# A change to a kernel

A Trainium2 kernel in raw Bass. Each change is traced through the code before it is run; then its result is given, and at the end why.

## The inputs

From the reference program:

~~~python
D_MODEL = 2048
BATCH = 1
SEQ = 256
DEPTH = 1
DEC_BATCH = 8
DEC_SEQ = 1
PAST_LEN = 2048
PAGE_SIZE = 128
HEAD_DIM = 128
N_HEADS = D_MODEL // HEAD_DIM
N_HEADS_SB = N_HEADS // 4
N_HEADS_MEM = 4
N_HEADS_DIL = N_HEADS - N_HEADS_SB - N_HEADS_MEM
W_DIL = N_HEADS_DIL * HEAD_DIM
W_SB = N_HEADS_SB * HEAD_DIM
W_MEM = N_HEADS_MEM * HEAD_DIM
PROJ_W = 3 * W_DIL + 3 * W_SB + W_MEM
DIL_PATTERNS = ((128, 1), (512, 4), (2048, 16))
WIN_MAX = max(w for w, _ in DIL_PATTERNS)
N_MEM = 256
D_FF = ((8 * D_MODEL // 3 + 255) // 256) * 256
ROPE_THETA = 10000.0
RMS_EPS = 1e-6
HALF_STEP = 0.5
Q_BLOCK = 128
ATTN_SCALE = HEAD_DIM ** -0.5
SB_BIAS_INIT = -6.0
POOL_NUM, POOL_DEN = 5, 4
kernel_name = 'hymba_dilated_stickbreak_memory_decoder_step'
~~~

The reference program's inputs, by name, type and shape:

~~~text
x_prompt: float32 [1, 256, 2048]
x_sample: float32 [8, 1, 2048]
mem_prompt: float32 [1, 256, 2048]
cache_win_k: float32 [1, 8, 2048, 8, 128]
cache_win_v: float32 [1, 8, 2048, 8, 128]
cache_sb_k: float32 [1, 160, 128, 4, 128]
cache_sb_v: float32 [1, 160, 128, 4, 128]
cache_mem_k: float32 [1, 8, 256, 4, 128]
cache_mem_v: float32 [1, 8, 256, 4, 128]
page_table: int32 [8, 16]
g_ffn1_pre: float32 [1, 2048]
w_ffn1_gu: float32 [1, 2048, 11264]
w_ffn1_down: float32 [1, 5632, 2048]
g_ffn1_post: float32 [1, 2048]
g_mix_pre: float32 [1, 2048]
w_in: float32 [1, 2048, 5120]
sb_bias: float32 [1, 4]
g_mem: float32 [1, 2048]
w_mem_kv: float32 [1, 2048, 1024]
g_out_a: float32 [1, 1024]
g_out_b: float32 [1, 512]
g_out_m: float32 [1, 512]
w_out: float32 [1, 2048, 2048]
g_mix_post: float32 [1, 2048]
g_ffn2_pre: float32 [1, 2048]
w_ffn2_gu: float32 [1, 2048, 11264]
w_ffn2_down: float32 [1, 5632, 2048]
g_ffn2_post: float32 [1, 2048]
~~~

## The kernel

This version passes the check below. Parts that the changes do not touch are left out, as marked.

~~~python
from contextlib import ExitStack
import numpy as np
import concourse.bass as bass
from concourse import mybir
F32 = mybir.dt.float32
F32R = mybir.dt.float32r
I32 = mybir.dt.int32
ACT = mybir.ActivationFunctionType
ALU = mybir.AluOpType
AX = mybir.AxisListType
P = 128
D_MODEL = 2048
SEQ = 256
DEC = 8
TOK = SEQ + DEC
# ... lines 16 to 18 left out
PAST = 2048
PAGE = 128
PAGES = PAST // PAGE
HD = 128
H_WIN, H_SB, H_MEM = 8, 4, 4
HEADS = H_WIN + H_SB + H_MEM
# ... lines 25 to 31 left out
AHEAD = 3
# ... lines 33 to 39 left out
IN_GROUPS = [0, 1, 6, 9, 2, 3, 7, 4, 5, 8]
KB, VA = 8, 12
# ... lines 42 to 63 stand in the diff
def decoder_step(nc, x_prompt, x_sample, mem_prompt, win_k, win_v, sb_k, sb_v, mem_k, mem_v, page_table,
                 gains, w_gu, w_down, w_in, sb_bias, w_mem_kv, w_out, consts, outs):
    (y_prompt, y_sample, nwk_p, nwv_p, nsk_p, nsv_p, nmk_p, nmv_p, nwk_s, nwv_s, nsk_s, nsv_s) = outs
    with ExitStack() as ctx:
        def sb(name, shape, dt=F32, where=ctx):
            return where.enter_context(nc.sbuf_tensor(name, shape, dt))
        def sem(name):
# ... lines 71 to 87 stand in the diff
        G = sb("G", [P, P])
        ident = sb("ident", [P, P])
        ones = sb("ones", [P, P])
        tri = sb("tri", [P, P])
        cosT = sb("cosT", [P, TOK])
        sinT = sb("sinT", [P, TOK])
# ... lines 94 to 99 stand in the diff
        pages = sb("pages", [1, DEC * PAGES], I32)
        root = sb("root", [P, TOK])
# ... lines 102 to 105 left out
        with ExitStack() as part:
            xh = sb("xh", [P, KT, TOK], F32R, part)
            xl = sb("xl", [P, KT, TOK], F32R, part)
# ... lines 109 to 117 stand in the diff
        xh_space = sb("xh_space", [P, 2 * KT * TOK])
        with ExitStack() as part:
            x_rows = sb("x_rows", [P, 2, D_MODEL], F32, part)
        with ExitStack() as part:
# ... lines 122 to 148 left out
        with ExitStack() as part:
            q_rows = sb("q_rows", [P, D_MODEL], F32, part)
        with ExitStack() as part:
            sm = sb("sm", [P, 2, 2, SEQ], F32, part)
# ... lines 153 to 166 stand in the diff
        first_loaded, const_loaded, rows_loaded, mem_loaded = sem("first_loaded"), sem("const_loaded"), sem("rows_loaded"), sem("mem_loaded")
        eps_ready = sem("eps_ready")
# ... lines 169 to 192 left out
        v_loaded = [sem(f"v_loaded{i}") for i in range(V_SLOTS)]
        x_parked, x_back, kv_scaled, sample_sq = (sem(n) for n in ("x_parked", "x_back", "kv_scaled", "sample_sq"))
        UPDATES = ["mix", "ffn2", "end"]
        y_scaled = {s: sem(f"y_scaled_{s}") for s in UPDATES}
# ... lines 197 to 206 stand in the diff
        s_soft, s_spent, s_rem, s_arg, s_weight = (
            sem(n) for n in ("s_soft", "s_spent", "s_rem", "s_arg", "s_weight"))
# ... lines 209 to 212 left out
        scored, s_free, a_made, e_made, p_made, b_done, c_made, pt_made, o_done, o_read = (
            sem(n) for n in ("scored", "s_free", "a_made", "e_made", "p_made", "b_done", "c_made", "pt_made",
# ... lines 215 to 220 left out
            return 2 * chunk
        def is_sb(h):
# ... lines 223 to 228 stand in the diff
            return t[:].rearrange("p (a t) -> p a t", a=1).to_broadcast([P, n, TOK])
        def take_rows(eng, r):
# ... lines 231 to 234 left out
            if r % 2 == 0:
                eng.activation(dst, src, ACT.Copy).then_inc(y_rows_made[0], 1)
# ... lines 237 to 240 left out
        def _(sp):
            def load_const(tile, src):
                sp.dma_start(tile, src).then_inc(const_loaded, 16)
            def load_chunk(n, slot, src, first=False):
                if not first:
                    sp.wait_ge(lo_made, 2 * n - 6)
                sp.dma_start(raw[:, slot], src).then_inc(w_loaded[slot], 16)
            for tile, src in ((gain_rows, gains), (ident, consts["ident"]), (ones, consts["ones"])):
                sp.dma_start(tile[:], src).then_inc(first_loaded, 16)
            for t in range(2):
                sp.dma_start(mem_rows[:, t], mem_prompt[0, P * t:P * t + P]).then_inc(mem_loaded, 16)
# ... lines 252 to 254 left out
            for t in range(2):
                sp.dma_start(x_rows[:, t], x_prompt[0, P * t:P * t + P]).then_inc(rows_loaded, 16)
            sp.dma_start(xs_rows[:], x_sample[:, 0]).then_inc(rows_loaded, 16)
            load_const(tri[:], consts["tri"])
            load_const(cosT[:], consts["cos"])
            load_const(sinT[:], consts["sin"])
# ... lines 261 to 266 stand in the diff
                load_chunk(n, n % 4, wmem[:, 4 * (n - 4):4 * (n - 4) + 4, 512:1024])
            def ffn(l, base):
# ... lines 269 to 288 left out
            def load_in(n):
                g, c = divmod(n, 4)
                if n < 40:
                    src, col = win_, IN_GROUPS[g]
                else:
                    src, col = wout, g - 10
                load_chunk(CH_IN + n, c, src[:, 4 * c:4 * c + 4, 512 * col:512 * col + 512])
            def load_tile(b, k, dst, done, pool, window, memory):
# ... lines 297 to 302 left out
                elif k < TILES_B - 1:
                    at, step, n = WIN_PARTS[k - PAGES // 2]
                    src = window[0][bass.ds(b, 1)][:, at:at + step * (n - 1) + 1:step]
                    sp.dma_start(dst[0:n], src.rearrange("a p h d -> p (a h d)")).then_inc(done, 32)
                else:
                    src = memory[0][bass.ds(b, 1)].rearrange("a (t p) h d -> p (a t) (h d)", p=P)
                    sp.dma_start(dst.rearrange("p (t n) -> p t n", t=2), src).then_inc(done, 32)
            def load_queries(b, head, n, s):
                sp.dma_start(q_rows[:, HD * head:HD * (head + n)],
                             q_scratch[b:b + 1, HD * head:HD * (head + n)].to_broadcast([P, HD * n])
                             ).then_inc(s, 16)
            for n in range(12):
                load_in(n)
# ... lines 316 to 322 stand in the diff
            for k in range(K_SLOTS):
                load_tile(0, k, k_cache[:, k], k_loaded[k], sb_k, win_k, mem_k)
            for n in range(16, 16 + 6):
                load_in(n)
            sp.wait_ge(q_stored, 16)
            n = 16 + 6
            for b in range(DEC):
                for k in range(TILES_B):
                    if k == 0:
                        sp.wait_ge(k_used, b * TILES_B + PAGES // 2)
                        load_queries(b, H_WIN, H_SB, q_loaded[0])
                    if k == PAGES // 2:
                        sp.wait_ge(k_used, b * TILES_B + TILES_B)
                        load_queries(b, H_WIN + H_SB, H_MEM, q_loaded[1])
                        load_queries(b, 0, H_WIN, q_loaded[1])
                    if b > 0 or k >= K_SLOTS:
                        sp.wait_ge(k_used, (b + 1) * TILES_B + k - K_SLOTS + 1)
                        load_tile(b, k, k_cache[:, k % K_SLOTS], k_loaded[k % K_SLOTS], sb_k, win_k, mem_k)
                    if k % 4 == 3 and n < 42:
# ... lines 342 to 362 stand in the diff
                load_in(n)
            ffn(1, CH_FFN2)
            for r in range(12):
                t, q = r % 3, r // 3
                sp.wait_ge(y_rows_made[r % 2], r // 2 + 1)
# ... lines 368 to 371 left out
                sp.dma_start(dst, src[:, 512 * q:512 * q + 512]).then_inc(y_stored, 16)
            sp.wait_ge(y_stored, 16 * 12)
        @block.tensor
        def _(pe):
            def unit(v, slot, rh, rl, k0, bank, width, first, last, done=None, guard=None):
                pe.wait_ge(lo_made, v + 1)
                for j in range(4):
# ... lines 379 to 381 left out
                    for kk in range(2):
# ... lines 383 to 386 left out
                        mm = pe.matmul(out, w_lo, rh(k0 + kk), start=False, stop=last and kk == 1)
# ... lines 388 to 390 left out
            def group(v, width, bank, done, guard, ready=None):
# ... lines 392 to 403 left out
            for k in range(KT):
                if k >= 4:
                    pe.wait_ge(turn_read, k - 3)
                for t in range(2):
                    mm = pe.transpose(ps[k % 4][:, P * t:P * t + P], mem_rows[:, t, P * k:P * k + P], ident[:])
# ... lines 409 to 426 left out
            for i, src in enumerate((memkT, memvT)):
                for t in range(2):
                    for h in range(H_MEM):
                        mm = pe.transpose(ps[2 * i + t][:, P * h:P * h + P], src[:, h, P * t:P * t + P], ident[:])
# ... lines 431 to 489 left out
            for b in range(4):
                for h in range(4):
                    mm = pe.transpose(ps[4 + b][0:DEC, HD * h:HD * h + HD], qT[:, 4 * b + h, SEQ:TOK], ident[:])
# ... lines 493 to 500 left out
            for r in range(18):
# ... lines 502 to 504 left out
                for h in range(4):
                    src = kv[:, 4 * grp + h]
                    if t < 2:
                        mm = pe.transpose(out[:, HD * h:HD * h + HD], src[:, P * t:P * t + P], ident[:])
                    else:
                        mm = pe.transpose(out[0:DEC, HD * h:HD * h + HD], src[:, SEQ:TOK], ident[:])
                mm.then_inc(kv_turned, 1)
            pe.wait_ge(new_prod, 2)
            pe.matmul(ps[6][:, 0:64], ones[:], small[:, 0, 0:64], start=True, stop=True).then_inc(new_score, 1)
            pe.wait_ge(s_spent, 1)
            pe.matmul(ps[5][:], tri[:], spent[:], start=True, stop=False, skip_group_check=True)
            pe.wait_ge(pages_summed, 5)
            page = DEC * H_SB
            pe.matmul(ps[5][:, 0:512 - page], ones[:], soft[:, page:512], start=False, stop=True,
# ... lines 519 to 527 stand in the diff
                if i >= 2:
                    pe.wait_ge(s_free if i - 2 < H_WIN + H_SB else e_made, i - 1)
                if H_WIN <= h < H_WIN + H_SB:
                    for t in range(2):
                        mm = pe.matmul(ps[bank][:, SEQ * t:SEQ * t + SEQ],
                                       kv[:, KB + h - H_WIN, P * t:P * t + P], qT[:, h, 0:SEQ],
                                       start=True, stop=True)
                else:
                    keys = kv[:, h, 0:SEQ] if h < H_WIN else memkT[:, h - H_WIN - H_SB]
                    for t in range(2):
                        mm = pe.matmul(ps[bank][:, SEQ * t:SEQ * t + SEQ], qT[:, h, P * t:P * t + P], keys,
                                       start=True, stop=True)
                mm.then_inc(scored, 1)
            def turn(i):
                h, bank = i, 2 + i % 2
# ... lines 543 to 545 left out
                if H_WIN <= h < H_WIN + H_SB:
# ... lines 547 to 549 left out
                    mm = pe.matmul(out[:, SEQ:512], tri[:], spent[:, SEQ:512], start=True, stop=True)
                else:
                    for kt in range(2):
                        for qt in range(2):
                            mm = pe.transpose(ps[bank][:, SEQ * kt + P * qt:SEQ * kt + P * qt + P],
                                              sm[:, i % 2, qt, P * kt:P * kt + P], ident[:])
                mm.then_inc(c_made, 1)
            def weigh(i):
# ... lines 558 to 561 left out
                for kt in range(2):
                    if h < H_WIN + H_SB:
                        val = v_rows[:, kt, HD * h:HD * h + HD]
                    else:
                        at = HD * (h - H_WIN - H_SB)
                        val = memv[:, kt, at:at + HD]
                    mm = pe.matmul(ps[4][:, 0:SEQ], val, pT[:, i % 2, kt], start=kt == 0, stop=kt == 1)
                mm.then_inc(o_done, 1)
            pe.wait_ge(kv_rows_made, 18)
            score(0)
            score(1)
# ... lines 573 to 610 stand in the diff
            u_out = unit_of(CH_OUT)
            for g in range(4):
                def guard(j):
                    if g == 0:
                        pe.wait_ge(o_read, HEADS)
# ... lines 616 to 624 left out
            for r in range(12):
# ... lines 626 to 630 left out
                for k in range(4):
                    src = xT[:, 4 * q + k]
                    if t < 2:
                        mm = pe.transpose(ps[r % 8][:, P * k:P * k + P], src[:, P * t:P * t + P], ident[:])
                    else:
                        mm = pe.transpose(ps[r % 8][0:DEC, P * k:P * k + P], src[:, SEQ:TOK], ident[:])
                mm.then_inc(y_turned, 1)
        @block.scalar
        def _(act):
# ... lines 640 to 690 left out
            def ffn(l, base, name, ready, ready_n, gain, before):
# ... lines 692 to 713 left out
                with act.Fori(0, (FF_STEPS - 1) // 2) as pair:
                    i = pair * 2 + 1
                    for a in range(2):
                        at = u0 - 8 + 24 * a + AHEAD
# ... lines 718 to 772 left out
            for r in range(18):
                grp, t = r // 3, r % 3
                act.wait_ge(kv_turned, r + 1)
                if grp < 3 or t == 2:
                    slot = used % 2
                    if used >= 2:
                        act.wait_ge(rows_stored[slot], 16 * (used // 2))
                    n = P if t < 2 else DEC
                    act.activation(rows[0:n, slot], ps[r % 4][0:n, :], ACT.Copy).then_inc(kv_rows_made, 1)
# ... lines 782 to 785 left out
            def softplus_neg(first):
                act.wait_ge(act_step, first)
                act.activation(soft[:], zt[:], ACT.Abs).then_inc(act_step, 1)
                act.wait_ge(act_step, first + 1)
                act.activation(soft[:], soft[:], ACT.Exp, scale=-1.0).then_inc(act_step, 1)
                act.wait_ge(act_step, first + 2)
                act.activation(soft[:], soft[:], ACT.Ln, bias=1.0).then_inc(s_soft, 1)
            act.wait_ge(z_kept, 3 * DEC)
            act.wait_ge(new_prod, 2)
            zv = zt[:].rearrange("p (g b h) -> p g b h", g=PAGES, b=DEC)
            for h in range(H_SB):
                act.activation(zv[:, :, :, h], zsb[:, :, :, h], ACT.Identity, scale=SCALE, bias=bias[:, h:h + 1]
# ... lines 798 to 804 stand in the diff
            act.activation(zsb[:].rearrange("p g b h -> p (g b h)"), low[:], ACT.Exp).then_inc(s_weight, 1)
# ... lines 806 to 834 left out
            def turned_weights(i):
                par = i % 2
                if is_sb(i):
# ... lines 838 to 840 left out
                    act.activation(pT[:, par].rearrange("p t q -> p (t q)"), low[:], ACT.Exp
                                   ).then_inc(s_weight, 1)
# ... lines 843 to 846 left out
                act.activation(pT[:, par].rearrange("p t q -> p (t q)"), ps[2 + par][:], ACT.Copy
                               ).then_inc(pt_made, 1)
            def take_output(i):
# ... lines 850 to 894 stand in the diff
            for i, (name, n) in enumerate((("out_a", W_WIN), ("out_b", W_SB), ("out_m", W_MEM))):
# ... lines 896 to 900 left out
            for slot in range(2):
                act.wait_ge(rows_stored[slot], 16 * 6)
# ... lines 903 to 919 left out
        def _(dve):
# ... lines 921 to 992 left out
            def ffn(l, base, name, gain, post_gain, then, bring_in=None):
# ... lines 994 to 1035 left out
                with dve.Fori(0, (FF_STEPS - 1) // 2) as pair:
                    i = pair * 2 + 1
                    for a in range(2):
                        at = u0 - 8 + 24 * a
# ... lines 1040 to 1068 left out
            def take_projection(g, a, dst, at):
                for j in range(4):
                    block_ready(j, in_done, g + a, g * 8 + (u_in + 8 * a + 7))
                    dve.tensor_tensor(dst[:, bass.ds(at + j, 1)].rearrange("p a t -> p (a t)"),
                                      ps[4 * a + j][:, 0:TOK], r_pre[:], ALU.mult).then_inc(in_read, 1)
# ... lines 1074 to 1082 left out
            def rope(x):
                step(dve.tensor_copy(swap[0:64], x[64:128]))
                step(dve.tensor_copy(swap[64:128], x[0:64]))
                settle()
                step(dve.tensor_tensor(swap[:], swap[:], over_heads(sinT, 8), ALU.mult))
# ... lines 1088 to 1094 stand in the diff
            dve.wait_ge(k_used, TILES_B)
            def sequence(b):
                dve.wait_ge(q_loaded[0], b * 16 + 16)
                for k in range(TILES_B):
                    slot = k % K_SLOTS
                    if k == PAGES // 2:
                        dve.wait_ge(q_loaded[1], b * 32 + 32)
                    dve.wait_ge(k_loaded[slot], b * (32 * TILES_B // K_SLOTS) + 32 * (k // K_SLOTS + 1))
# ... lines 1103 to 1114 left out
                    else:
                        for t in range(2):
                            for h in range(H_MEM):
                                ins = dot(P, 512 * t + HD * h, H_WIN + H_SB + h, 88 + 4 * t + h)
                    ins.then_inc(k_used, 1)
# ... lines 1120 to 1128 stand in the diff
                sequence(b)
            dve.wait_ge(kv_scaled, H_WIN)
            rope(kv[:, 0:H_WIN])
            with dve.Fori(DEC // 2, DEC) as b:
                sequence(b)
            dve.wait_ge(kv_scaled, 24)
            dve.wait_ge(roped, 2)
            dve.tensor_copy(per_head(small[:, 5, 0:64], H_WIN), heads_first(kv[:, VA:VA + H_WIN, SEQ:TOK])
# ... lines 1137 to 1145 stand in the diff
                                     ).then_inc(s_spent, 1)
            step(dve.scalar_tensor_tensor(out=low[:], in0=zt[:], scalar=0.0, in1=soft[:], op0=ALU.min,
                                          op1=ALU.subtract))
# ... lines 1149 to 1159 left out
                cur, other = other, cur
            dve.wait_ge(new_score, 1)
# ... lines 1162 to 1177 stand in the diff
            dve.wait_ge(den_done, 1)
            step(dve.scalar_tensor_tensor(out=small[:, 4, 0:64], in0=small[:, 3, 0:64], scalar=3.0,
                                          in1=ps[4][:, 0:64], op0=ALU.mult, op1=ALU.add))
            step(dve.tensor_copy(small[:, 4, 64:96], ps[4][:, 64:96]))
# ... lines 1182 to 1184 left out
            step(dve.reciprocal(small[:, 4], small[:, 4]))
            dve.wait_ge(unit_used, unit_of(CH_IN + 40))
# ... lines 1187 to 1199 stand in the diff
                par = i % 2
                if is_sb(i):
# ... lines 1202 to 1209 left out
                    dve.memset(mx[:, par, 0:1], 0.0).then_inc(a_made, 1)
                    return
                dve.wait_ge(scored, i + 1)
                if i < H_WIN:
                    if i >= 2:
                        dve.wait_ge(c_made, i - 1)
                    for t in range(2):
                        ins = dve.tensor_tensor_reduce(sm[:, par, t], ps[par][:, SEQ * t:SEQ * t + SEQ],
                                                       mask_far[:, t], 1.0, 3 * FAR, ALU.add, ALU.max,
                                                       mx[:, par, t:t + 1])
                    ins.then_inc(s_free, 1)
# ... lines 1221 to 1226 stand in the diff
                dve.tensor_scalar(mx[:, par, 2:4], mx[:, par, 0:2], -SCALE, None, ALU.mult).then_inc(a_made, 1)
            def second_pass(i):
# ... lines 1229 to 1240 left out
            def remaining(i):
                dve.wait_ge(c_made, i + 1)
                dve.tensor_tensor(low[:], low[:], ps[2 + i % 2][:], ALU.subtract).then_inc(s_arg, 1)
            def mask_weights(i):
                dve.wait_ge(s_weight, 2 + i - H_WIN)
# ... lines 1246 to 1276 stand in the diff
            dve.tensor_tensor(heads_first(qT[:, 0:H_WIN, SEQ:TOK]), per_head(small[:, 5, 0:64], H_WIN),
                              per_head(small[:, 4, 0:64], H_WIN), ALU.mult).then_inc(sample_out, 1)
            dve.tensor_copy(qT[:, H_WIN:H_WIN + H_SB, SEQ:TOK], o_all[:, H_WIN:H_WIN + H_SB]
                            ).then_inc(sample_out, 1)
            dve.tensor_tensor(heads_first(qT[:, H_WIN + H_SB:HEADS, SEQ:TOK]),
                              heads_first(o_all[:, H_WIN + H_SB:HEADS]),
                              per_head(small[:, 4, 64:96], H_MEM), ALU.mult).then_inc(sample_out, 1)
# ... lines 1284 to 1287 left out
            for a, (h, n) in enumerate(((0, H_WIN), (H_WIN, H_SB), (H_WIN + H_SB, H_MEM))):
                dve.tensor_reduce(acc[:, a, SEQ:TOK], zt[:, DEC * h:DEC * (h + n)].rearrange(
                    "p (h b) -> p b h", b=DEC), AX.X, ALU.add).then_inc(sample_sq, 1)
            dve.wait_ge(sample_out, 3)
            dve.wait_ge(o_read, HEADS)
# ... lines 1293 to 1328 left out
        def _(pool):
# ... lines 1330 to 1349 left out
            def add_square(name, k, before):
# ... lines 1351 to 1355 left out
                else:
                    pool.wait_ge(squared[name], k)
                    pool.tensor_tensor(acc[:, 0], acc[:, 0], sq[:, k % 2], ALU.add).then_inc(squared[name], 1)
            def update(name, before=None):
                for k in range(KT + 4):
                    if k < KT:
                        pool.wait_ge(y_scaled[name], k + 1)
                        pool.tensor_tensor(xT[:, k], xT[:, k], y[:, k], ALU.add).then_inc(x_ready[name], 1)
                    if before is not None and k % 2 == 1 and k >= 5:
                        add_square(name, k - 5, before)
# ... lines 1366 to 1376 stand in the diff
                pool.wait_ge(o_read, h + 1)
                x = qT[:, h, 0:SEQ]
                if n == 0:
                    if a == 0:
                        pool.wait_ge(summed, nth("mix"))
                    pool.tensor_tensor(acc[:, a, 0:SEQ], x, x, ALU.mult).then_inc(squared[name], 1)
# ... lines 1383 to 1436 left out
            for r in range(18):
# ... lines 1438 to 1445 left out
                if grp < 3 or t == 2:
                    store(dst, rows[0:(P if t < 2 else DEC), used % 2], rows_stored[used % 2])
# ... lines 1448 to 1464 stand in the diff
            update("ffn2", "postm")
# ... lines 1466 to 1473 left out
def shape_constants():
# ... lines 1475 to 1484 left out
    before = (s.T < q.T).astype(f)
    parts = np.zeros((P, 3), f)
# ... lines 1487 to 1492 stand in the diff
        "tri": (p[:, None] > p[None, :]).astype(f),
        "cos": np.concatenate([cos, cos]),
        "sin": np.concatenate([-sin, sin]),
# ... lines 1496 to 1501 stand in the diff
           g_mix_pre, w_in, sb_bias, g_mem, w_mem_kv, g_out_a, g_out_b, g_out_m, w_out, g_mix_post,
# ... lines 1503 to 1509 left out
    def given(name, a):
        a = _np.ascontiguousarray(a)
        arrays[name] = a
        return nc.dram_tensor(name, a.shape, _mybir.dt.from_np(a.dtype), kind="ExternalInput").ap()
# ... lines 1514 to 1533 left out
~~~

## The check

Each version is built for the chip and then run in the instruction-level simulator with its race detector on. The run must end, and the outputs must be finite and agree with the reference within bounds. A version can fail by a data race, a semaphore race, a deadlock, NaN or inf, wrong values, a read of memory that it has not written, or a refusal by the build. The simulator fills memory that was never written with NaN and refuses most reads of bytes that still belong to an earlier tile.

## Change 1, to the kernel above

~~~diff
--- before.py
+++ after.py
@@ -42,22 +42,17 @@
 WIN_PARTS = [(1920, 1, 128), (0, 16, 96), (1536, 4, 96)]
 TILES_B = PAGES // 2 + 3 + 1
 K_SLOTS = 4
-V_SLOTS = 6
-SPLIT_SLOTS = 3
+V_SLOTS = 7
 V_TILES = DEC * TILES_B
 SHARE = 8
-def sum_of(tile, j):
-    b, k = divmod(tile, TILES_B)
-    if k < PAGES // 2:
-        return 4 * b, k == 0 and j == 0, k == PAGES // 2 - 1 and j == 1
-    if k < TILES_B - 1:
-        return 4 * b + 1 + j, k == PAGES // 2, k == TILES_B - 2
-    return 4 * b + 3, j == 0, j == 1
 def tile_rows(tile):
     k = tile % TILES_B
     return WIN_PARTS[k - PAGES // 2][2] if PAGES // 2 <= k < TILES_B - 1 else P
 def sums_ended(tile):
-    return [sum_of(tile, j)[0] for j in range(2) if tile >= 0 and sum_of(tile, j)[2]]
+    if tile < 0:
+        return []
+    b, k = divmod(tile, TILES_B)
+    return [2 * b] if k == PAGES // 2 - 1 else [2 * b + 1] if k == TILES_B - 1 else []
 def share(i, part=None):
     at = (0, SHARE) if part is None else ((0, 3), (3, 5), (5, SHARE))[part]
     return range(min(SHARE * i + at[0], V_TILES), min(SHARE * i + at[1], V_TILES))
@@ -71,17 +66,12 @@
             return ctx.enter_context(nc.semaphore(name))
         with ExitStack() as part:
             sb("first_chunks", [P, 2, 4, 512], F32, part)
-            vh = [sb(f"vh{i}", [P, 1024], F32R, part) for i in range(2)]
-            vl = [sb(f"vl{i}", [P, 1024], F32R, part) for i in range(2)]
+            sums = sb("sums", [P, 2, 512], F32, part)
         raw = sb("raw", [P, RAW_SLOTS, 4, 512])
         wh = sb("wh", [P, UNIT_SLOTS, 2, 512], F32R)
         wl = sb("wl", [P, UNIT_SLOTS, 2, 512], F32R)
         with ExitStack() as part:
             k_cache = sb("k_cache", [P, K_SLOTS, 1024], F32, part)
-        with ExitStack() as part:
-            weights = sb("weights", [P, 2 * TILES_B, DEC, 8], F32R, part)
-            sums = sb("sums", [8, 3, 512], F32, part)
-            vl.append(sb("vl2", [P, 1024], F32R, part))
         xT = sb("xT", [P, KT, TOK])
         memkT = sb("memkT", [P, H_MEM, N_MEM])
         memv = sb("memv", [P, 2, W_MEM])
@@ -94,6 +84,7 @@
         win_count = sb("win_count", [P, 2, SEQ])
         sb_mask = sb("sb_mask", [P, 2, SEQ])
         part_count = sb("part_count", [P, 3])
+        pick = sb("pick", [P, 4, DEC * 4])
         eps = sb("eps", [P, 2])
         r_out = sb("r_out", [P, TOK])
         bias = sb("bias", [P, H_SB])
@@ -109,9 +100,6 @@
         with ExitStack() as part:
             v_cache = sb("v_cache", [P, V_SLOTS, 1024], F32, part)
             rows = sb("rows", [P, 2, 512], F32, part)
-            vh.append(sb("vh2", [P, 1024], F32R, part))
-        with ExitStack() as part:
-            o_rows = sb("o_rows", [DEC, 2, D_MODEL], F32, part)
         with ExitStack() as part:
             out_rows = sb("out_rows", [P, 2, D_MODEL], F32, part)
             out_rows_s = sb("out_rows_s", [DEC, D_MODEL], F32, part)
@@ -153,14 +141,13 @@
             pT = sb("pT", [P, 2, 2, SEQ], F32, part)
         head_space = sb("head_space", [P, D_MODEL])
         zsb = sb("zsb", [P, PAGES, DEC, H_SB])
-        zw = sb("zw", [P, DEC, 3, H_WIN])
-        zm = sb("zm", [P, DEC, 2, H_MEM])
+        zw = sb("zw", [P, 6, DEC, 4])
+        zm = sb("zm", [P, 2, DEC, H_MEM])
         zb = sb("zb", [P, 96])
         small = sb("small", [P, 6, 96])
         mx = sb("mx", [P, 2, 6])
         ps = [ctx.enter_context(nc.psum_tensor(f"ps{i}", [P, 512], F32)) for i in range(8)]
         q_scratch = nc.dram_tensor("q_scratch", (DEC, D_MODEL), F32, kind="Internal").ap()
-        o_scratch = nc.dram_tensor("o_scratch", (DEC, 4, 2, 4 * 512), F32, kind="Internal").ap()
         x_park = nc.dram_tensor("x_park", (P, KT * TOK), F32, kind="Internal").ap()
         w_loaded = [sem(f"w_loaded{i}") for i in range(RAW_SLOTS)]
         hi_made, lo_made, unit_used = sem("hi_made"), sem("lo_made"), sem("unit_used")
@@ -197,10 +184,7 @@
         sq_made = {s: sem(f"sq_made_{s}") for s in ("post1", "mix", "postm", "ffn2", "post2")}
         pages_summed = sem("pages_summed")
         k_used, z_kept = sem("k_used"), sem("z_kept")
-        weight_hi, weight_lo = sem("weight_hi"), sem("weight_lo")
-        vh_made, vl_made, v_weighed = sem("vh_made"), sem("vl_made"), sem("v_weighed")
-        sum_taken, sum_stored = sem("sum_taken"), [sem(f"sum_stored{i}") for i in range(3)]
-        o_loaded, o_joined, o_turned = sem("o_loaded"), sem("o_joined"), sem("o_turned")
+        v_weighed, sum_taken, sum_picked = sem("v_weighed"), sem("sum_taken"), sem("sum_picked")
         new_prod, new_score = sem("new_prod"), sem("new_score")
         top_part, top_all, p_arg, p_exp, p_ready, den_done = (
             sem(n) for n in ("top_part", "top_all", "p_arg", "p_exp", "p_ready", "den_done"))
@@ -223,6 +207,8 @@
             return H_WIN <= h < H_WIN + H_SB
         def per_head(ap, n):
             return ap.rearrange("p (b h) -> p b h", h=n)
+        def halves(ap):
+            return ap.rearrange("p (b a h) -> p a b h", a=2, h=4)
         def heads_first(ap):
             return ap.rearrange("p h b -> p b h")
         def over_heads(t, n):
@@ -261,6 +247,7 @@
             load_const(win_count[:], consts["win_count"])
             load_const(sb_mask[:], consts["sb_mask"])
             load_const(part_count[:], consts["part_count"])
+            load_const(pick[:], consts["pick"])
             load_const(bias[:], sb_bias.to_broadcast([P, H_SB]))
             load_const(pages[:], page_table.rearrange("b p -> (b p)").rearrange("(a n) -> a n", a=1))
             for n in range(4, 8):
@@ -316,7 +303,7 @@
             sp.wait_ge(squared["mix"], KT)
             sp.wait_ge(xl_ready["mix"], KT)
             sp.dma_start(x_park, xT[:].rearrange("p k t -> p (k t)")).then_inc(x_parked, 16)
-            sp.wait_ge(const_loaded, 16 * 8)
+            sp.wait_ge(const_loaded, 16 * 9)
             for n in range(12, 16):
                 load_in(n)
             sp.wait_ge(x_parked, 16)
@@ -342,21 +329,14 @@
                         load_in(n)
                         n += 1
             sp.wait_ge(unit_used, unit_of(CH_IN + 40))
+            load_in(42)
             for tile in range(V_TILES):
                 if tile >= V_SLOTS:
-                    sp.wait_ge(vl_made, tile - V_SLOTS + 1)
+                    sp.wait_ge(v_weighed, tile - V_SLOTS + 1)
                 load_tile(tile // TILES_B, tile % TILES_B, v_cache[:, tile % V_SLOTS], v_loaded[tile % V_SLOTS],
                           sb_v, win_v, mem_v)
-            for i in range(3):
-                sp.wait_ge(sum_stored[i], 16 * len(range(i, 4 * DEC, 3)))
-            sp.wait_ge(vl_made, V_TILES)
-            for h in range(4):
-                for part in range(2):
-                    at = 512 * h + HD * h
-                    sp.dma_start(o_rows[:, part].rearrange("b (g h c) -> b g h c", g=4, h=4)[:, :, h],
-                                 o_scratch[:, :, part, at:at + HD]).then_inc(o_loaded, 16)
             sp.wait_ge(v_weighed, V_TILES)
-            for n in range(42, 45):
+            for n in range(43, 45):
                 load_in(n)
             sp.dma_start(xT[:].rearrange("p k t -> p (k t)"), x_park).then_inc(x_back, 16)
             for n in range(45, 56):
@@ -519,9 +499,9 @@
                       skip_group_check=True).then_inc(s_rem, 1)
             pe.wait_ge(p_ready, 3)
             for c in range(3):
-                pe.matmul(ps[4][:, 0:64], ones[:], zw[:, :, c, :], start=c == 0, stop=c == 2)
+                pe.matmul(ps[4][:, 0:64], ones[:], zw[:, 2 * c:2 * c + 2].rearrange("p a b h -> p b a h"), start=c == 0, stop=c == 2)
             for c in range(2):
-                mm = pe.matmul(ps[4][:, 64:96], ones[:], zm[:, :, c, :], start=c == 0, stop=c == 1)
+                mm = pe.matmul(ps[4][:, 64:96], ones[:], zm[:, c], start=c == 0, stop=c == 1)
             mm.then_inc(den_done, 1)
             def score(i):
                 h, bank = i, i % 2
@@ -573,38 +553,56 @@
             pe.wait_ge(banks_open, 1)
             def weigh_values(tile):
                 b, k = divmod(tile, TILES_B)
-                n, slot = tile_rows(tile), tile % SPLIT_SLOTS
-                pe.wait_ge(vl_made, tile + 1)
+                n = tile_rows(tile)
+                pe.wait_ge(v_loaded[tile % V_SLOTS], 32 * (tile // V_SLOTS + 1))
+                if k == 0 and b >= 1:
+                    pe.wait_ge(sum_taken, 2 * b - 1)
+                if k == PAGES // 2 and b >= 1:
+                    pe.wait_ge(sum_taken, 2 * b)
                 for j in range(2):
-                    number, first, last = sum_of(tile, j)
-                    if first and number >= 3:
-                        pe.wait_ge(sum_taken, number - 2)
-                    out = ps[5 + number % 3]
-                    part = slice(512 * j, 512 * j + 512)
-                    pe.matmul(out[0:8, :], weights[0:n, 2 * k + j, b], vh[slot][0:n, part],
-                              start=first, stop=False, skip_group_check=True)
-                    mm = pe.matmul(out[0:4, :], weights[0:n, 2 * k + j, b, 0:4], vl[slot][0:n, part],
-                                   start=False, stop=last, skip_group_check=True)
+                    values = v_cache[0:n, tile % V_SLOTS, 512 * j:512 * j + 512]
+                    if k < PAGES // 2:
+                        bank, q, first, last = 5, (2 * k + j) % 4, k < 2, k >= PAGES // 2 - 2
+                        by = zsb[:, 2 * k + j].rearrange("p b h -> p (b h)")
+                    elif k < TILES_B - 1:
+                        c = k - PAGES // 2
+                        bank, q, first, last = 6, j, c == 0, c == 2
+                        by = zw[0:n, 2 * c + j].rearrange("p b h -> p (b h)")
+                    else:
+                        bank, q, first, last = 6, 2 + j, True, True
+                        by = zm[:, j].rearrange("p b h -> p (b h)")
+                    mm = pe.matmul(ps[bank][32 * q:32 * q + 32, :], by, values, start=first, stop=last)
                 mm.then_inc(v_weighed, 1)
-            pe.wait_ge(weight_lo, 5)
+            def pick_sums(tile):
+                for number in sums_ended(tile):
+                    pe.wait_ge(sum_taken, number + 1)
+                    b = number // 2
+                    heads = range(H_WIN, H_WIN + H_SB) if number % 2 == 0 else [*range(H_WIN), *range(H_WIN + H_SB, HEADS)]
+                    for h in heads:
+                        kind = 0 if number % 2 == 0 else 1 + h // 4 if h < H_WIN else 3
+                        at = HD * (h % 4)
+                        mm = pe.matmul(ps[7][:, DEC * h + b:DEC * h + b + 1], sums[:, number % 2, at:at + HD],
+                                       pick[:, kind, 4 * b + h % 4:4 * b + h % 4 + 1], start=True, stop=True)
+                    mm.then_inc(sum_picked, 1)
+            pe.wait_ge(p_ready, 3)
+            pe.wait_ge(s_weight, 1)
             for i in range(HEADS):
                 for part in range(2):
                     for tile in share(i, part):
                         weigh_values(tile)
+                        pick_sums(tile - 2)
                 if i >= 1:
                     weigh(i - 1)
                 if i + 2 < HEADS:
                     score(i + 2)
                 for tile in share(i, 2):
                     weigh_values(tile)
+                    pick_sums(tile - 2)
+                    if tile == V_TILES - 1:
+                        pick_sums(tile - 1)
+                        pick_sums(tile)
                 turn(i)
             weigh(HEADS - 1)
-            pe.wait_ge(sum_taken, 4 * DEC)
-            pe.wait_ge(o_joined, 1)
-            for h in range(HEADS):
-                mm = pe.transpose(ps[5][:, DEC * h:DEC * h + DEC], o_rows[:, 0, HD * h:HD * h + HD],
-                                  ident[0:DEC, 0:DEC])
-            mm.then_inc(o_turned, 1)
             pe.wait_ge(sample_sq, 3)
             for i, name in enumerate(("out_a", "out_b", "out_m")):
                 sum_partitions(name, i, a=i)
@@ -798,7 +796,7 @@
                                ).then_inc(act_step, 1)
             softplus_neg(4)
             act.wait_ge(p_arg, 6)
-            for t in (zw[:].rearrange("p b c h -> p (b c h)"), zm[:].rearrange("p b c h -> p (b c h)"),
+            for t in (zw[:].rearrange("p c b h -> p (c b h)"), zm[:].rearrange("p c b h -> p (c b h)"),
                       small[:, 3, 0:64]):
                 act.activation(t, t, ACT.Exp, scale=SCALE).then_inc(p_exp, 1)
             act.wait_ge(s_arg, 1)
@@ -850,45 +848,28 @@
                 act.wait_ge(o_done, i + 1)
                 act.activation(qT[:, i, 0:SEQ], ps[4][:, 0:SEQ], ACT.Copy
                                ).then_inc(o_read, 1)
-            def upper_values(tile):
-                act.wait_ge(v_loaded[tile % V_SLOTS], 32 * (tile // V_SLOTS + 1))
-                if tile >= SPLIT_SLOTS:
-                    act.wait_ge(v_weighed, tile - SPLIT_SLOTS + 1)
-                n, slot = tile_rows(tile), tile % SPLIT_SLOTS
-                act.activation(vh[slot][0:n], v_cache[0:n, tile % V_SLOTS], ACT.Copy).then_inc(vh_made, 1)
             def take_sums(tile):
                 for number in sums_ended(tile):
                     act.wait_ge(v_weighed, tile + 1)
-                    if number >= 3:
-                        act.wait_ge(sum_stored[number % 3], 16 * (number // 3))
-                    act.activation(sums[:, number % 3], ps[5 + number % 3][0:8, :], ACT.Copy
-                                   ).then_inc(sum_taken, 1)
-            act.wait_ge(s_weight, 1)
-            act.activation(weights[:, 0:PAGES, :, 0:4], zsb[:], ACT.Copy).then_inc(weight_hi, 1)
-            act.wait_ge(p_ready, 3)
-            for c in range(3):
-                act.activation(weights[:, PAGES + 2 * c:PAGES + 2 * c + 2, :, 0:4],
-                               zw[:, :, c].rearrange("p b (a h) -> p a b h", a=2), ACT.Copy).then_inc(weight_hi, 1)
-            act.activation(weights[:, PAGES + 6:PAGES + 8, :, 0:4], zm[:].rearrange("p b t h -> p t b h"), ACT.Copy
-                           ).then_inc(weight_hi, 1)
+                    if number >= 2:
+                        act.wait_ge(sum_picked, number - 1)
+                    act.activation(sums[:, number % 2], ps[5 + number % 2][:], ACT.Copy).then_inc(sum_taken, 1)
             exps(0)
-            def split_values(i, part):
+            def values_summed(i, part):
                 for tile in share(i, part):
-                    upper_values(tile)
-                    take_sums(tile - 2)
+                    take_sums(tile - 1)
                     if tile == V_TILES - 1:
-                        take_sums(tile - 1)
                         take_sums(tile)
             for i in range(HEADS):
-                split_values(i, 0)
+                values_summed(i, 0)
                 if i >= 1:
                     turned_weights(i - 1)
                 if i >= 2:
                     take_output(i - 2)
-                split_values(i, 1)
+                values_summed(i, 1)
                 if i + 1 < HEADS:
                     exps(i + 1)
-                split_values(i, 2)
+                values_summed(i, 2)
             turned_weights(HEADS - 1)
             take_output(HEADS - 2)
             take_output(HEADS - 1)
@@ -1088,7 +1069,7 @@
                 step(dve.tensor_tensor(x, x, over_heads(cosT, 8), ALU.mult))
                 settle()
                 dve.tensor_tensor(x, x, swap[:], ALU.add).then_inc(roped, 1)
-            dve.wait_ge(const_loaded, 16 * 8)
+            dve.wait_ge(const_loaded, 16 * 9)
             dve.wait_ge(in_read, 16)
             rope(qT[:, 0:H_WIN])
             dve.memset(zb[:], FAR).then_inc(k_used, TILES_B)
@@ -1120,9 +1101,9 @@
                 dve.wait_ge(k_used, b * TILES_B + 2 * TILES_B)
                 dve.tensor_copy(zsb[:, :, bass.ds(b, 1), :], zb[:, 0:64].rearrange(
                     "p (g b h) -> p g b h", g=PAGES, b=1)).then_inc(z_kept, 1)
-                dve.tensor_copy(zw[:, bass.ds(b, 1)].rearrange("p b c h -> p (b c h)"), zb[:, 64:88]
+                dve.tensor_copy(zw[:, :, bass.ds(b, 1), :], zb[:, 64:88].rearrange("p (c b h) -> p c b h", c=6, b=1)
                                 ).then_inc(z_kept, 1)
-                dve.tensor_copy(zm[:, bass.ds(b, 1)].rearrange("p b c h -> p (b c h)"), zb[:, 88:96]
+                dve.tensor_copy(zm[:, :, bass.ds(b, 1), :], zb[:, 88:96].rearrange("p (c b h) -> p c b h", c=2, b=1)
                                 ).then_inc(z_kept, 1)
                 dve.wait_ge(z_kept, b * 3 + 3)
             with dve.Fori(0, DEC // 2) as b:
@@ -1137,9 +1118,10 @@
                             ).then_inc(new_prod, 1)
             dve.tensor_tensor(per_head(small[:, 0, 0:64], H_WIN), heads_first(qT[:, 0:H_WIN, SEQ:TOK]),
                               heads_first(kv[:, 0:H_WIN, SEQ:TOK]), ALU.mult).then_inc(new_prod, 1)
-            dve.tensor_reduce(per_head(small[:, 1, 0:64], H_WIN), zw[:].rearrange("p b c h -> p b h c"), AX.X,
-                              ALU.max).then_inc(top_part, 1)
-            dve.tensor_reduce(per_head(small[:, 1, 64:96], H_MEM), zm[:].rearrange("p b c h -> p b h c"), AX.X,
+            for a in range(2):
+                dve.tensor_reduce(halves(small[:, 1, 0:64])[:, a], zw[:, a:6:2].rearrange("p c b h -> p b h c"),
+                                  AX.X, ALU.max).then_inc(top_part, 1)
+            dve.tensor_reduce(per_head(small[:, 1, 64:96], H_MEM), zm[:].rearrange("p c b h -> p b h c"), AX.X,
                               ALU.max).then_inc(top_part, 1)
             dve.wait_ge(s_soft, 1)
             dve.scalar_tensor_tensor(out=spent[:], in0=zt[:], scalar=0.0, in1=soft[:], op0=ALU.max, op1=ALU.add
@@ -1162,16 +1144,16 @@
             dve.wait_ge(top_all, 1)
             step(dve.tensor_tensor(small[:, 2, 0:64], small[:, 2, 0:64], ps[6][:, 0:64], ALU.max))
             settle()
-            top_w, top_m = per_head(small[:, 2, 0:64], H_WIN), per_head(small[:, 2, 64:96], H_MEM)
+            top_w, top_m = halves(small[:, 2, 0:64]), per_head(small[:, 2, 64:96], H_MEM)
             for c in range(3):
-                dve.tensor_tensor(zw[:, :, c, :], zw[:, :, c, :], top_w, ALU.subtract).then_inc(p_arg, 1)
+                dve.tensor_tensor(zw[:, 2 * c:2 * c + 2], zw[:, 2 * c:2 * c + 2], top_w, ALU.subtract).then_inc(p_arg, 1)
             for c in range(2):
-                dve.tensor_tensor(zm[:, :, c, :], zm[:, :, c, :], top_m, ALU.subtract).then_inc(p_arg, 1)
+                dve.tensor_tensor(zm[:, c], zm[:, c], top_m, ALU.subtract).then_inc(p_arg, 1)
             dve.tensor_tensor(small[:, 3, 0:64], ps[6][:, 0:64], small[:, 2, 0:64], ALU.subtract
                               ).then_inc(p_arg, 1)
             dve.wait_ge(p_exp, 3)
             for c in range(3):
-                dve.tensor_scalar(zw[:, :, c, :], zw[:, :, c, :], part_count[:, c:c + 1], None, ALU.mult
+                dve.tensor_scalar(zw[:, 2 * c:2 * c + 2], zw[:, 2 * c:2 * c + 2], part_count[:, c:c + 1], None, ALU.mult
                                   ).then_inc(p_ready, 1)
             dve.wait_ge(s_rem, 1)
             dve.tensor_tensor(low[:], low[:], ps[5][:], ALU.subtract).then_inc(s_arg, 1)
@@ -1187,13 +1169,6 @@
             step(dve.tensor_scalar(mask_far[:].rearrange("p t s -> p (t s)"),
                                    win_count[:].rearrange("p t s -> p (t s)"), 0.5, FAR, ALU.is_lt, ALU.mult))
             settle()
-            for i, (at, n, z) in enumerate(
-                    [(0, PAGES, zsb[:])]
-                    + [(PAGES + 2 * c, 2, zw[:, :, c].rearrange("p b (a h) -> p a b h", a=2)) for c in range(3)]
-                    + [(PAGES + 6, 2, zm[:].rearrange("p b t h -> p t b h"))]):
-                dve.wait_ge(weight_hi, i + 1)
-                dve.tensor_tensor(weights[:, at:at + n, :, 4:8], z, weights[:, at:at + n, :, 0:4].bitcast(F32),
-                                  ALU.subtract).then_inc(weight_lo, 1)
             dve.memset(mx[:], 0.0).then_inc(banks_open, 1)
             dve.wait_ge(banks_open, 1)
             def first_pass(i):
@@ -1221,6 +1196,7 @@
                     dve.wait_ge(s_free, i + 1)
                 else:
                     dve.wait_ge(c_made, i - 1)
+                    dve.wait_ge(a_made, i - 1)
                     step(dve.tensor_reduce(mx[:, par, 0:2], ps[par][:].rearrange("p (t s) -> p t s", t=2), AX.X,
                                            ALU.max))
                     settle()
@@ -1246,31 +1222,20 @@
                 out = pT[:, i % 2].rearrange("p t q -> p (t q)")
                 dve.tensor_tensor(out, out, sb_mask[:].rearrange("p t s -> p (t s)"), ALU.mult
                                   ).then_inc(pt_made, 1)
-            def lower_values(i, part):
-                for tile in share(i, part):
-                    dve.wait_ge(vh_made, tile + 1)
-                    n, slot = tile_rows(tile), tile % SPLIT_SLOTS
-                    dve.tensor_tensor(vl[slot][0:n], v_cache[0:n, tile % V_SLOTS], vh[slot][0:n].bitcast(F32),
-                                      ALU.subtract).then_inc(vl_made, 1)
             first_pass(0)
             for i in range(HEADS):
-                lower_values(i, 0)
                 if i >= 1 and is_sb(i - 1):
                     remaining(i - 1)
                 if i + 1 < HEADS and not is_sb(i + 1):
                     first_pass(i + 1)
-                lower_values(i, 1)
                 if i >= 1 and is_sb(i - 1):
                     mask_weights(i - 1)
                 if is_sb(i):
                     first_pass(i)
                 else:
                     second_pass(i)
-                lower_values(i, 2)
-            dve.wait_ge(o_loaded, 16 * 8)
-            dve.tensor_tensor(o_rows[:, 0], o_rows[:, 0], o_rows[:, 1], ALU.add).then_inc(o_joined, 1)
-            dve.wait_ge(o_turned, 1)
-            o_all = ps[5][:, 0:HEADS * DEC].rearrange("p (h b) -> p h b", b=DEC)
+            dve.wait_ge(sum_picked, 2 * DEC)
+            o_all = ps[7][:, 0:HEADS * DEC].rearrange("p (h b) -> p h b", b=DEC)
             step(dve.tensor_tensor(per_head(small[:, 5, 0:64], H_WIN), per_head(small[:, 5, 0:64], H_WIN),
                                    heads_first(o_all[:, 0:H_WIN]), ALU.add))
             settle()
@@ -1366,11 +1331,6 @@
                         add_square(name, k - 4, before)
             def store(dst, src, s=stored):
                 pool.dma_start(dst, src).then_inc(s, 16)
-            def store_sum(number):
-                pool.wait_ge(sum_taken, number + 1)
-                b, group = number // 4, (2, 0, 1, 3)[number % 4]
-                pool.dma_start(o_scratch[b, group].rearrange("a (h n) -> (a h) n", h=4), sums[:, number % 3]
-                               ).then_inc(sum_stored[number % 3], 16)
             def head_square(h):
                 a = (h >= H_WIN) + (h >= H_WIN + H_SB)
                 name, n = ("out_a", "out_b", "out_m")[a], h - (0, H_WIN, H_WIN + H_SB)[a]
@@ -1448,17 +1408,11 @@
                     used += 1
                 else:
                     store(dst, v_rows[:, t, 512 * (grp - 3):512 * (grp - 3) + 512])
-            pool.wait_ge(top_part, 2)
+            pool.wait_ge(top_part, 3)
             pool.partition_all_reduce(small[:, 2], small[:, 1], P, bass.bass_isa.ReduceOp.max).then_inc(top_all, 1)
             for i in range(HEADS + 2):
                 if i >= 2:
                     head_square(i - 2)
-                for tile in share(i):
-                    ended = sums_ended(tile - 2)
-                    if tile == V_TILES - 1:
-                        ended += sums_ended(tile - 1) + sums_ended(tile)
-                    for number in ended:
-                        store_sum(number)
             for k in range(KT):
                 add_square("postm", k, "out_m")
             pool.wait_ge(x_back, 16)
@@ -1487,6 +1441,10 @@
     for c, (at, step, n) in enumerate(WIN_PARTS):
         back = PAST - (at + step * p[:n])
         parts[:n, c] = (back <= 128).astype(f) + ((back % 4 == 0) & (back <= 512)) + (back % 16 == 0)
+    picks = np.zeros((P, 4, DEC * 4), f)
+    for kind, quadrants in enumerate(((0, 1, 2, 3), (0,), (1,), (2, 3))):
+        for at in quadrants:
+            picks[32 * at:32 * at + 32, kind] = np.eye(32, dtype=f)
     return {
         "ident": np.eye(P, dtype=f),
         "ones": np.ones((P, P), f),
@@ -1496,6 +1454,7 @@
         "win_count": np.ascontiguousarray(count.reshape(2, P, SEQ).transpose(1, 0, 2).astype(f)),
         "sb_mask": np.ascontiguousarray(before.reshape(2, P, SEQ).transpose(1, 0, 2)),
         "part_count": parts,
+        "pick": picks,
     }
 def kernel(x_prompt, x_sample, mem_prompt, cache_win_k, cache_win_v, cache_sb_k, cache_sb_v,
            cache_mem_k, cache_mem_v, page_table, g_ffn1_pre, w_ffn1_gu, w_ffn1_down, g_ffn1_post,
~~~

### Trace

1. Hunks in order.
 - Constants: V_SLOTS 6→7, SPLIT_SLOTS and `sum_of` go, `sums_ended` gives two sums per sequence.
 - SBUF: vh, vl, weights and o_rows go. `sums` becomes [P,2,512] after `first_chunks`, in the part that closes before `raw`. `pick` is added, and zw/zm are reordered to chunk-first.
 - DRAM and semaphores: o_scratch goes, and `sum_picked` replaces several semaphores.
 - SP: a ninth constant load, `load_in(42)` moved ahead of the value tiles, and the V slot guard moved to v_weighed.
 - PE: the denominators take the new layout, `weigh_values` writes quadrants of ps[5]/ps[6], and `pick_sums` writes ps[7].
 - ACT: value splitting goes, and `take_sums` copies whole banks into sums.
 - DVE: zw/zm views change, top_part has three increments, an a_made wait is added, and o_all moves to ps[7].
 - Pool: waits top_part 3, and store_sum goes.
 - Host: picks.

2. Constants count. The `load_const` calls are tri, cos, sin, win_count, sb_mask, part_count, pick, bias and pages, which makes 9. Both waits are `16 * 9`. DVE passes that wait before rope, and PE reaches pick only after `banks_open`, which DVE increments later. The pick data is therefore in place.

3. Layout of zw. `zb[:, 64:88]` holds c, a, h in 24 columns. Viewed with c=6, index 2c+a matches `zw[0:n, 2 * c + j]` and `zw[:, 2 * c:2 * c + 2]`. `halves` views small as (b a h) → a b h, shape [P,2,8,4], equal to the zw slice. The denominator rhs is "p b a h", again b-major with 8 heads, so columns 0:64 agree. zm gives 32 columns in b h order for 64:96. The tops make 2+1 = 3 increments and Pool waits 3. This closes.

4. Quadrant sums. Is a zero region shared by two open groups?
 - For k=0, q is 0 and 1; for k=1, q is 2 and 3. `first = k < 2` starts each quadrant once, and k=6,7 stop them.
 - The Trainium skill's PSUM page makes the cleared region bank × written quadrants, so four groups in different quadrants are independent.
 - Bank 6 uses q 0,1 for the window (c = 0..2) and q 2,3 for memory, started once each.
 - Output starts 0/32/64/96 are valid column tiles. Each `by` has 32 columns, and K is 128 or 96 with matching rows on both operands.
 - All 128 partitions of each bank are written before the copy.

5. Picking. Kind 0 sums all four quadrants, kinds 1 and 2 take window halves for heads 0-3 and 4-7, and kind 3 sums quadrants 2 and 3. Column 4b+h%4 selects row 4b+h%4 of the quadrants. The rows of other sequences are multiplied by zero and are finite. Output column 8h+b fits `o_all`'s (h b). Every start=True pick has a single matmul, so clearing bits costs nothing.

6. Bank handshakes.
 - Sequence b=1, k=0 waits sum_taken 1, which means number 0 has been copied from ps[5].
 - b=1, k=8 waits 2, so number 1 has been copied from ps[6].
 - b=7 waits 13 and 14.
 - ACT waits v_weighed tile+1; number 2 waits sum_picked 1, so slot 0 has been read; number 15 waits 14.
 - PE picks number n after sum_taken n+1.
 - The final DVE wait is 16 = 2·DEC.
 These counts agree.

7. Could the interleave hang? PE at tile t weighs t, then picks t-2. ACT takes sum t-2 at its own step for tile t-1, which is earlier in the same share order. At tile 95 (head 11, part 2) PE picks 93, 94 and 95, while ACT takes 94 and 95 after v_weighed 96. No cycle shows. The V slots close too: tile 7 waits v_weighed 1, and PE expects 32 on slot 0 for tile 0 and 64 for tile 7.

8. Earlier readers of banks 5 and 6. ps[5] is read by `low - ps[5]`, then s_arg, then ACT's exp and s_weight; PE waits s_weight 1. The ps[6] reads precede p_exp and p_ready 3. Both are ordered.

9. Removed blocks. DVE's new `a_made, i - 1` wait comes just before its reduction into mx. It asks for a count that earlier passes supply, so it cannot block on its own later work. `o_all` in ps[7] is read before the sample_out 3 wait, and PE's next step after the heads waits sample_sq 3, which appears only from later DVE work. The printed lines show no conflict there.

10. Where does `sums` lie? `first_chunks` is [P,2,4,512] F32: 2·4·512·4 = 16384 bytes per partition. `sums` follows in the same part, 2·512·4 = 4096 bytes, so offsets 16384 to 20479 from the part's base. The part then closes and `raw = sb("raw", [P, RAW_SLOTS, 4, 512])` takes the same base. One raw slot is 4·512·4 = 8192 bytes. Slots 0 and 1 are covered by `first_chunks`; slot 2 is 16384 to 24575. `sums` is therefore the first half of raw slot 2.

11. Who uses raw slot 2 during the sums? `load_in(42)`: divmod(42, 4) = (10, 2), so c = 2 and `load_chunk(CH_IN + n, c, ...)` writes `raw[:, 2]`. It is now issued before the value tiles. Its guard is lo_made 2·(CH_IN+42)-6, which only proves that chunk 38 and earlier were split. In the old code 42 came after `sp.wait_ge(v_weighed, V_TILES)`, which kept slot 2 free for `vh`; 43 and 44 still wait there.

12. Does anything order that DMA with ACT's `act.activation(sums[:, number % 2], ...)`? ACT waits v_weighed 8, which follows PE's v_loaded waits, which follow later DMAs from SP. The skill's DMA page says completion is not FIFO per issuing engine. No printed wait on w_loaded[2] stands between them. Could the split of chunk 42 come first in an unprinted line? In the passing code chunk 42 loads only after v_weighed 96, which needs ACT and DVE to run their head loops as far as tile 95 in head 11, so an earlier split would have hung there; the printed changes move none. The split thus comes after tile 95's step in head 11, and by then sums 0 to 15 have overwritten half of slot 2.

13. Weighing. The DMA write of raw slot 2 and ACT's writes and PE's reads of sums touch the same bytes on every schedule. Even if the DMA landed early, w_out's chunk 42 would be corrupted before its split. The race detector should meet the unordered writes at the first sum, ahead of wrong values or a stale-tile read. The rest traced clean, so a data race is the forecast.

Verdict before the run: it fails with a data race (chance of passing: 5 in 100).

### Result

The version read memory that it had not written, or went out of bounds.

~~~text
RuntimeError: Attempt to read data for sbuf tensor raw (id: 8) accessed memory that's potentially conflicting with
  - sums (line 64, 
~~~

## Trying a fix

Steps 10 to 13 found this. The cut message's read of `raw` (id: 8) is likely chunk 42's split; the conflicting `sums` (its "line 64" is its declaration) overlays slot 2. Slot 3 suits `sums`, since chunk 43 loads late, but number 15 also needs a `sum_picked` wait.

~~~diff
--- before.py
+++ after.py
@@ -66,5 +66,5 @@
             return ctx.enter_context(nc.semaphore(name))
         with ExitStack() as part:
-            sb("first_chunks", [P, 2, 4, 512], F32, part)
+            sb("first_chunks", [P, 3, 4, 512], F32, part)
             sums = sb("sums", [P, 2, 512], F32, part)
         raw = sb("raw", [P, RAW_SLOTS, 4, 512])
@@ -337,4 +337,5 @@
                           sb_v, win_v, mem_v)
             sp.wait_ge(v_weighed, V_TILES)
+            sp.wait_ge(sum_picked, 2 * DEC)
             for n in range(43, 45):
                 load_in(n)
~~~

`sums` moves to bytes 24576 to 28671, the first half of slot 3, so chunk 42 keeps slot 2 to itself. PE consumed chunk 39 before the weighing, which frees slot 3. Chunk 43 now waits for all 16 picks, and those need no later chunk, so no deadlock is expected. With four raw slots, as the indices suggest, no space is added. The risk left is a second fault among the left-out bank or split waits. Chance of passing: 85 in 100.

The patched version passed the check.

The run confirms that the patch cures the fault: chunk 42 keeps its early load and `sums` shares bytes with slot 3 instead. The patched version was not run on a chip. No run tested the `sum_picked` wait alone; it also holds chunk 44 and the `xT` reload. By the printed lines, putting `load_in(42)` after that wait would mend it too (not run), but gives up the early load. The number of raw slots and the split of chunk 42 stand in left-out lines, so the patch rests on four slots and on the split that step 12 infers. "line 64" is not the declaration of `sums` but the `sbuf_tensor` line in `sb`.

## Why change 1 failed

The deciding rule comes from the check's statement and the message: most reads of bytes that belong to another tile are refused. Sixteen sums are copied between the early load and its likely reader, the split of the chunk.

In the earlier passing kernel the first two `vh` and the first two `vl` tiles covered slots 2 and 3, but chunks 42 and 43 loaded only after `sp.wait_ge(v_weighed, V_TILES)`.

A chip would be harmed as well (not run): if the chunk lands first, the copies replace half of that `w_out` slot before its split.

The trace in hindsight. Steps 10 to 12 found the cause, and their arithmetic recounts correctly. The forecast failed in step 13: "The race detector should meet the unordered writes at the first sum, ahead of wrong values or a stale-tile read." That the writes are unordered was assumed and never tested.

Step 12 had already concluded that the split of chunk 42 comes after all the sums, so, where the load lands before them, its read of `raw` meets bytes last written as `sums`. The overlap of two names in one place was the direct evidence for the ownership refusal.

No run shows a race between the DMA and the ACT copies reported. The patched version passed, so no second fault showed.

To carry over. When a load is moved earlier into a buffer that shares its bytes with another name, list that name's writes and reads between the load and the load's reader. A write there can spoil the loaded data, and a read there can find the loaded data instead of its own. Expect most reads of another tile's bytes to be refused, or a race to be reported where neither a wait nor an explicit drain orders the accesses.
